# A change to a kernel

A Trainium2 kernel in raw Bass. Each change is traced through the code before it is run; then its result is given, and at the end why.

## The inputs

From the reference program:

~~~python
D_MODEL = 1024
BATCH = 1
SEQ = 256
DEPTH = 2
D_MIX = D_MODEL
CONV_W = D_MIX // 4
CONV_K = 31
POOL_W = D_MIX // 4
POOL_WINDOWS = (2, 4, 8, 16)
POOL_G = 4
POOL_GW = POOL_W // POOL_G
HEAD_DIM = 64
ATTN_W = D_MIX // 2
N_HEADS = ATTN_W // HEAD_DIM
IDX_HEADS = 4
IDX_DIM = 64
TOPK_MAX = 256
Q_BLOCK = 128
ROPE_THETA = 10000.0
PLE_DIM = 256
EPS = 1e-6
SPLITS = (CONV_W, CONV_W, CONV_W,
          POOL_W, POOL_W,
          ATTN_W, ATTN_W, ATTN_W, ATTN_W,
          IDX_HEADS * IDX_DIM, IDX_DIM, IDX_HEADS)
D_IN = 3 * CONV_W + 2 * POOL_W + 4 * ATTN_W + IDX_HEADS * IDX_DIM + IDX_DIM + IDX_HEADS
CTX_LEN = 256
GRID_W = 64
NEG_INF = -1e30
GLA_HEADS = 6
GLA_DK = 32
GLA_DV = 64
GLA_LOWRANK = 16
GLA_TAU = 16.0
GLA_CHUNK = 16
ROPE_BASE = 10000.0
SC_WIDTH = 256
SC_GROUPS = 4
NA_HEADS = 6
NA_DH = 64
NA_WIN_ROWS = 8
NA_WIN_COLS = 16
FFN_DIM = 2816
GLA_QK = GLA_HEADS * GLA_DK
GLA_V = GLA_HEADS * GLA_DV
NA_W = NA_HEADS * NA_DH
_drawn_inputs = setup_inputs
def setup_inputs(seed=0):
    out = dict(first_inputs(seed))
    for name, value in second_inputs(seed + 1).items():
        if name != "x":
            out[name + "_2"] = value
    return out
def setup_inputs(seed=0):
    import zlib
    import numpy as np
    out = dict(_drawn_inputs(seed))
    spreads = {}
    factors = {'conv_dw_b': 4.73,
     'conv_ln_b': 8.0,
     'conv_pw_b': 5.814,
     'pool_b': 6.271,
     'gla_wg2_fw_2': 2.916,
     'gla_bg_fw_2': 8.0,
     'gla_wg2_bw_2': 2.872,
     'gla_bg_bw_2': 8.0,
     'gla_norm_g_2': 6.386,
     'sc_conv_b_2': 8.0,
     'na_rpb_2': 64.0,
     'ffn_conv_b_2': 7.119,
     'norm_ffn_g_2': 2.962}
    for name, (base, spread) in spreads.items():
        noise = np.random.default_rng([zlib.crc32(name.encode()), seed]).standard_normal(out[name].shape)
        drawn = base * np.exp(spread * noise) if base else spread * noise
        out[name] = __import__('jax').numpy.asarray(drawn.astype(out[name].dtype))
    for name, factor in factors.items():
        out[name] = (out[name] * factor).astype(out[name].dtype)
    return out
~~~

## The kernel

This version passes the check below. Parts that the changes do not touch are left out, as marked.

~~~python
from contextlib import ExitStack
import numpy as np
import concourse.bass as bass
from concourse import mybir
F32 = mybir.dt.float32
F32R = mybir.dt.float32r
ALU = mybir.AluOpType
ACT = mybir.ActivationFunctionType
AX_X = mybir.AxisListType.X
P = 128
T = 256
TC = 512
TT = T // P
D = 1024
KS = D // P
DEPTH = 2
UNIT = 1024
EPS = 1e-6
CONV_W, CONV_K, POOL_W = 256, 31, 256
POOL_WINDOWS = (2, 4, 8, 16)
HD, NH1 = 64, 8
IDXH = 4
# ... lines 23 to 26 left out
Z1 = {n: TILES1.index(n) for n in TILES1}
# ... lines 28 to 33 left out
NAH = 6
FFN = 2816
FT = FFN // P
# ... lines 37 to 41 left out
Z2 = {n: TILES2.index(n) for n in TILES2}
NZ2 = len(TILES2)
LAT_ONLY = ("nq", "r", "scb", "scc", "scx")
VW = 384
def param_columns():
    cols, at = {}, 0
    def add(name, n):
# ... lines 49 to 64 left out
ROW_U = 4
ROW_TILES = 12
def unit_widths():
    w, plain = [], []
    def add(widths):
        w.extend(widths)
        plain.extend([False] * len(widths))
    def rows(n):
        w.extend([UNIT] * (n * ROW_U))
        plain.extend([True] * (n * ROW_U))
    for _ in range(DEPTH):
# ... lines 76 to 105 left out
def build(nc, ws, prm, cc, c1, c2, xt, ptin, mat1, bv1, wgp, nab, out):
    with ExitStack() as ctx:
        sems = {}
        def S(name):
            if name not in sems:
                sems[name] = ctx.enter_context(nc.semaphore(name))
            return sems[name]
        def sb(stack, name, shape, dt=F32):
            return stack.enter_context(nc.sbuf_tensor(name, shape, dt))
        X = sb(ctx, "X", [P, KS, TC])
# ... lines 116 to 126 left out
        def cst(name):
            a, n = CC[name]
            return CST[:, a:a + n]
# ... lines 130 to 132 left out
        st = ExitStack()
        K1 = sb(st, "K1", [P, NC1])
        Z = sb(st, "Z", [P, NZ1, T])
        V1 = sb(st, "V1", [P, TT, 512])
# ... lines 137 to 141 left out
        WI = sb(st, "WI", [P, TT, IDXH])
        RL = sb(st, "RL", [P, 2, T])
# ... lines 144 to 153 stand in the diff
        CT = sb(st, "CT", [P, 2, T])
# ... lines 155 to 161 left out
        MS1 = sb(st, "MS1", [P, 4, T])
        st.close()
        mix = ExitStack()
# ... lines 165 to 170 stand in the diff
        GTA = sb(st, "GTA", [P, 4, VW])
        KQ = sb(st, "KQ", [P, 2, TC])
        BM = sb(st, "BM", [P, 2, 6])
        BC = sb(st, "BC", [P, 2, TC])
# ... lines 175 to 191 stand in the diff
        st = ExitStack()
        SQ2 = sb(st, "SQ2", [P, KS, TC])
        TB2 = sb(st, "TB2", [P, KS, TC])
        MS2 = sb(st, "MS2", [P, 4, TC])
        st.close()
        st = ExitStack()
# ... lines 198 to 202 left out
        bank = [ctx.enter_context(nc.psum_tensor(f"bank{i}", [P, 512], F32)) for i in range(8)]
# ... lines 204 to 209 left out
        def bc(ap, n):
            return ap.unsqueeze(1).broadcast_to([ap.shape[0], n, ap.shape[1]])
        def bl(ap, n):
            return ap.unsqueeze(2).broadcast_to([ap.shape[0], ap.shape[1], n])
        def half(h):
            return slice(64 * (h % 2), 64 * (h % 2) + 64)
# ... lines 216 to 225 left out
        class Side:
            def __init__(self, eng, name):
                self.eng, self.name, self.seen, self.u, self.tile = eng, name, {}, 0, 0
            def nth(self, name, k=1):
                self.seen[name] = self.seen.get(name, 0) + k
                return self.seen[name]
# ... lines 232 to 243 stand in the diff
        def _(sp):
# ... lines 245 to 252 left out
            sp.wait_ge(S("x_new"), KS * (DEPTH + 2))
# ... lines 254 to 256 left out
        def _(pool):
# ... lines 258 to 265 left out
            for l in range(DEPTH):
# ... lines 267 to 271 left out
                if l == 0:
                    pool.dma_start(X[:, :, T:TC], xt[:, :, T:TC]).then_inc(S("ld_ctx"), 16)
                pool.wait_ge(S("z_freed"), me.nth("z_freed", 18))
                nc.gpsimd.tensor_copy(PP[:, :, 16:], Z[:, Z1["pin"]:Z1["pin"] + 2, :]).then_inc(S("pool_chain"), 1)
                pool.wait_ge(S("pool_chain"), me.nth("pool_chain"))
                for j in range(4):
                    s = PP[:] if j == 0 else PS[:, j - 1, :, :]
                    nc.gpsimd.tensor_tensor(PS[:, j, :, 16:], s[:, :, 16:], s[:, :, 16 - (1 << j):16 + T - (1 << j)],
                                            ALU.add).then_inc(S("pool_chain"), 1)
# ... lines 281 to 288 left out
                nc.gpsimd.tensor_tensor(PD[:], PD[:], PP[:, :, 16:], ALU.subtract).then_inc(S("pool_ready"), 1)
# ... lines 290 to 296 stand in the diff
                pool.dma_start(K2[:], c2).then_inc(S("ld_c2"), 16)
                pool.dma_start(WG[:], wgp[l]).then_inc(S("ld_c2"), 16)
                pool.wait_ge(S("g_ready"), me.nth("g_ready", 4))
                for i in range(2 * GH):
# ... lines 301 to 303 left out
                    g = GT[:, :, d * 192 + h * GDK:d * 192 + (h + 1) * GDK]
# ... lines 305 to 316 stand in the diff
        def _(pe):
            me = Side(pe, "pe")
            held, made = {}, {}
            def read_by(b, freed):
                made[freed] = made.get(freed, 0) + 1
                held[b] = (S(freed), made[freed])
# ... lines 323 to 328 left out
            def rows(b, s0=0, s1=KS):
                if s0 == 0 and b in held:
                    pe.wait_ge(*held[b])
                for s in range(s0, s1):
                    u = me.u
                    if s % 2 == 0:
                        pe.wait_ge(S(f"raw{u % RAW}"), 16 * (u // RAW + 1))
                    ins = nc.tensor.matmul(bank[b][0:2, :], CV2[:, s, :], RAWB[:, u % RAW, (s % 2) * 512:(s % 2 + 1) * 512],
                                           start=(s == 0), stop=(s == KS - 1))
                    if s % 2 == 1:
                        ins.then_inc(S("unit_done"), 1)
                        me.u += 1
            def columns(b):
                pe.wait_ge(S("rows_copied"), me.nth("rows_copied"))
                for j in range(4):
                    ins = nc.tensor.matmul(bank[b][:, 2 * j:2 * j + 2], ROWS[:, j * P:(j + 1) * P], cst("ident")[0:2, 0:2],
                                           start=True, stop=True)
                ins.then_inc(S("cols_ready"), 1)
                read_by(b, "mod_done")
# ... lines 348 to 390 left out
            def stats(n, sq, p0=0, p1=KS // 2):
                if p0 == 0 and 4 in held:
                    pe.wait_ge(*held[4])
                for p in range(p0, p1):
# ... lines 395 to 399 left out
                    else:
                        ins.then_inc(S("ms_ready"), 1)
                        read_by(4, "ms_eps")
            def stats_behind(m, n, sq):
                if m in (5, 7):
# ... lines 405 to 444 stand in the diff
                rows(5)
                if l == 0:
                    stats(T, Y1)
                rows(6)
                columns(5)
# ... lines 450 to 459 left out
                def index(i):
                    qt, h, b = i // IDXH, i % IDXH, 6 + i % 2
                    nk = P * (qt + 1)
# ... lines 463 to 468 left out
                for t in range(NZ1):
# ... lines 470 to 475 left out
                    if t == 16:
# ... lines 477 to 479 left out
                        for qt in range(TT):
                            if 6 + qt in held:
                                pe.wait_ge(*held[6 + qt])
# ... lines 483 to 489 left out
                        index(2 * (t - 17) + 1)
# ... lines 491 to 505 stand in the diff
                    if 5 in held:
                        pe.wait_ge(*held[5])
                    for k in range(2):
                        ins = nc.tensor.matmul(bank[5][:, 0:T], cst("ones256"), src[:, k, :], start=(k == 0), stop=(k == 1))
# ... lines 510 to 524 stand in the diff
                        pe.wait_ge(*held[2 + m])
# ... lines 526 to 528 left out
                    read_by(2 + m, "pw_freed")
# ... lines 530 to 568 left out
            for l in range(DEPTH):
# ... lines 570 to 653 left out
                for h in range(GH):
# ... lines 655 to 705 left out
                    if uc:
                        for t in range(2):
                            ins = nc.tensor.matmul(bank[b][r, T:TC], V2[:, 2 + t, vh], AF[:, 1, t, :],
                                                   start=(t == 0), stop=(t == 1))
                    ins.then_inc(S("gpv_done"), 1)
                    if h % 2 == 1:
                        read_by(b, "og_read")
# ... lines 713 to 732 stand in the diff
                    stats_behind(m, n, SQ2)
                if uc:
                    rows(5)
                    rows(6)
# ... lines 737 to 745 left out
        def _(act):
            me = Side(act, "act")
            split = 0
            def A(out, in_, func=ACT.Copy, **kw):
                return nc.scalar.activation(out, in_, func, **kw)
# ... lines 751 to 780 left out
            def copy_rows(b, u):
                act.wait_ge(S("unit_done"), u)
                if made_rows[0] > 0:
                    act.wait_ge(S("cols_ready"), me.nth("cols_ready"))
                made_rows[0] += 1
                A(ROWS[:], bank[b][0:2, :]).then_inc(S("rows_copied"), 1)
# ... lines 787 to 809 left out
            def split_hi(n, src, o, given, slabs=range(KS)):
# ... lines 811 to 833 stand in the diff
            act.dma_start(PRM[:], prm).then_inc(S("ld_prm"), 16)
# ... lines 835 to 838 left out
            for l in range(DEPTH):
# ... lines 840 to 849 left out
                for t in range(NZ1):
                    unit()
                    A(Z[:, t, :], bank[me.next_tile()][:, 0:T], ACT.Identity, bias=prm_col(f"bin{l}", t)).then_inc(S("z_freed"), 1)
                    if t == 4:
                        act.wait_ge(S("z_freed"), me.nth("z_freed", 5))
                        A(SG[:], Z[:, Z1["glu"]:Z1["glu"] + 2, :], ACT.Sigmoid).then_inc(S("glu_ready"), 1)
                    if t == 16:
                        for qt in range(TT):
                            act.wait_ge(S("wi_ready"), me.nth("wi_ready"))
                            A(WI[:, qt, :], bank[6 + qt][:, 0:IDXH]).then_inc(S("wi_freed"), 1)
                    if 17 <= t < 21:
                        for i in (2 * (t - 17), 2 * (t - 17) + 1):
                            nk = P * (i // IDXH + 1)
# ... lines 863 to 865 left out
                            A(RL[:, i % 2, 0:nk], bank[6 + i % 2][:, 0:nk], ACT.Relu, scale=HD ** -0.5).then_inc(S("idx_freed"), 1)
                    if t == 22:
                        act.wait_ge(S("rl_used"), me.nth("rl_used", 2))
                    if t == 24:
                        act.wait_ge(S("z_freed"), me.nth("z_freed", 20))
                        A(GT1[:, 0:2, :], Z[:, Z1["cgate"]:Z1["cgate"] + 2, :], ACT.Silu)
                        A(GT1[:, 2:4, :], Z[:, Z1["pgate"]:Z1["pgate"] + 2, :], ACT.Silu)
                        A(GT1[:, 4:6, :], Z[:, Z1["agate"]:Z1["agate"] + 2, :], ACT.Silu)
                act.wait_ge(S("z_freed"), me.nth("z_freed", NZ1 - 25))
# ... lines 875 to 888 stand in the diff
                    A(Y1[:, 2 + m, :], bank[2 + m][:, 0:T], ACT.Identity, bias=PB[:, m:m + 1],
                      scale=prm_col(f"pools{l}", m)).then_inc(S("pw_freed"), 1)
# ... lines 891 to 897 left out
                for m in range(2):
                    act.wait_ge(S("pw_ready"), me.nth("pw_ready"))
                    A(Y1[:, m, :], bank[m][:, 0:T], ACT.Identity, bias=prm_col(f"pwb{l}", m)).then_inc(S("pw_freed"), 1)
# ... lines 901 to 934 left out
            for l in range(DEPTH):
# ... lines 936 to 1033 left out
                        output_hi(h // 2 - 2)
                act.wait_ge(S("gpv_done"), me.nth("gpv_done"))
                A(OM[:, 0, 0:n], bank[6 + (GH // 2 - 1) % 2][:, 0:n], ACT.Square).then_inc(S("osq_ready"), 1)
                output_hi(GH // 2 - 2)
                def end_of_gated(i):
                    if i == 2:
                        guess(OM[:, 1, 0:n], OM[:, 2, 0:n], "oms_eps")
                        act.wait_ge(S("sc_ready"), me.nth("sc_ready", 2))
                        for k in range(2):
                            A(NHI[:, 3 + k, 0:n], ZB[:, Z2["scx"] + k, 0:n]).then_inc(S("xh_ready"), 1)
                    if i == 5:
# ... lines 1045 to 1057 stand in the diff
                guess(MS2[:, 0, 0:n], MS2[:, 2, 0:n], "ms_eps")
                if uc:
                    plain(2 * ROW_U)
# ... lines 1061 to 1067 left out
                for p in range(FT + 2):
                    if p < FT:
                        for w in range(2):
# ... lines 1071 to 1074 left out
                            A(CF[:, w, p % 3, 0:n], bank[me.next_tile()][:, 0:n], ACT.Identity,
                              bias=prm_col(f"fb{l}", j), scale=prm_col(f"fw{l}", 2 * FT + j)).then_inc(S("centre_ready"), 1)
# ... lines 1077 to 1086 left out
        def _(dve):
# ... lines 1088 to 1112 left out
            def rsqrt(m, g, t, out):
                dve.wait_ge(S("rs_guess"), me.nth("rs_guess"))
                for o in (g, out):
                    V.scalar_tensor_tensor(t, m, -0.5, g, ALU.mult, ALU.mult).then_inc(S("dve_chain"), 1)
                    dve.wait_ge(S("dve_chain"), me.nth("dve_chain"))
                    V.tensor_tensor(t, t, g, ALU.mult).then_inc(S("dve_chain"), 1)
                    dve.wait_ge(S("dve_chain"), me.nth("dve_chain"))
                    V.scalar_tensor_tensor(o, t, 1.5, g, ALU.add, ALU.mult).then_inc(S("dve_chain"), 1)
                    dve.wait_ge(S("dve_chain"), me.nth("dve_chain"))
            def stats(n, ms):
                dve.wait_ge(S("ms_ready"), me.nth("ms_ready"))
                V.tensor_scalar(ms[:, 0, 0:n], bank[4][:, 0:n], EPS, None, ALU.add).then_inc(S("ms_eps"), 1)
                rsqrt(ms[:, 0, 0:n], ms[:, 2, 0:n], ms[:, 1, 0:n], ms[:, 3, 0:n])
            def split_lo(n, src, o, done, slabs=range(KS)):
                for s in slabs:
                    dve.wait_ge(S("xh_ready"), me.nth("xh_ready"))
                    V.tensor_tensor(NLO[:, s, o:o + n], src[:, s, 0:n], NHI[:, s, o:o + n].bitcast(F32), ALU.subtract).then_inc(S(done), 1)
            def modulation(b):
                l, first = taken[0] // ROW_TILES, 4 * (taken[0] % ROW_TILES)
                taken[0] += 1
                dve.wait_ge(S("cols_ready"), me.nth("cols_ready"))
# ... lines 1134 to 1163 stand in the diff
            dve.wait_ge(S("dve_chain"), me.nth("dve_chain"))
            dve.wait_ge(S("ld_c1"), 16)
            for l in range(DEPTH):
# ... lines 1167 to 1176 left out
                for t in range(TT):
                    V.tensor_tensor(V1[:, t, :], bank[t][:], BV[:], ALU.add).then_inc(S("v_freed"), 1)
# ... lines 1179 to 1191 left out
                def index(i):
                    qt, h = i // IDXH, i % IDXH
                    nk = P * (qt + 1)
# ... lines 1195 to 1202 left out
                def topk(qt, r0, r1):
                    nk = P * (qt + 1)
                    sc, causal = SC[:, qt, 0:nk], c1v("causal")[:, qt * T:qt * T + nk]
                    if r0 == 0:
                        V.tensor_tensor(sc, sc, causal, ALU.add).then_inc(S("dve_chain"), 1)
# ... lines 1208 to 1214 left out
                        V.tensor_scalar(MB[:, qt, 0:nk], sc, -2.0e38, -1.0e30, ALU.is_gt, ALU.mult).then_inc(S("dve_chain"), 1)
                        dve.wait_ge(S("dve_chain"), me.nth("dve_chain"))
                        V.tensor_tensor(MB[:, qt, 0:nk], MB[:, qt, 0:nk], causal, ALU.add).then_inc(S("dve_chain"), 1)
# ... lines 1218 to 1232 left out
                for t in range(NZ1):
# ... lines 1234 to 1248 left out
                    if t == 17:
                        dve.wait_ge(S("wi_freed"), me.nth("wi_freed", TT))
# ... lines 1251 to 1266 left out
                plain(3 * ROW_U)
# ... lines 1268 to 1283 stand in the diff
                dve.wait_ge(S("o_freed"), me.nth("o_freed", 4))
                dve.wait_ge(S("pw_freed"), me.nth("pw_freed", 2))
                for m in range(2, KS):
                    V.tensor_tensor(Y1[:, m, :], Y1[:, m, :] if m < 4 else OB[:, m - 4, :], GT1[:, m, :], ALU.mult).then_inc(S("y_ready"), 1)
# ... lines 1288 to 1295 left out
                V.tensor_tensor(PLEH[:, 1, :, :], PIN[:], PLEH[:, 0, :, :].bitcast(F32), ALU.subtract).then_inc(S("ple_split"), 1)
                for m in range(KS):
                    unit()
                    V.tensor_tensor(X[:, m, 0:T], X[:, m, 0:T], bank[me.next_tile()][:, 0:T], ALU.add).then_inc(S("wo_freed"), 1)
# ... lines 1300 to 1310 left out
                    V.tensor_tensor(Y1[:, m, :], Y1[:, m, :], SG[:, m % 2, :], ALU.mult).then_inc(S("dve_chain"), 1)
# ... lines 1312 to 1352 left out
            for l in range(DEPTH):
# ... lines 1354 to 1377 left out
                    V.tensor_tensor(a, a, x, ALU.mult).then_inc(S("dve_chain"), 1)
                    dve.wait_ge(S("dve_chain"), me.nth("dve_chain"))
                    w = [prm_col(f"scw{l}", 2 * tap + k) for tap in range(3)]
                    V.tensor_scalar(x, a, w[1], prm_col(f"scbias{l}", k), ALU.mult, ALU.add).then_inc(S("dve_chain"), 1)
                    dve.wait_ge(S("dve_chain"), me.nth("dve_chain"))
                    a, y = seq(a, n), seq(x, n)
                    V.scalar_tensor_tensor(y[:, :, 1:], a[:, :, :-1], w[0], y[:, :, 1:], ALU.mult, ALU.add).then_inc(S("dve_chain"), 1)
                    dve.wait_ge(S("dve_chain"), me.nth("dve_chain"))
                    V.scalar_tensor_tensor(y[:, :, :-1], a[:, :, 1:], w[2], y[:, :, :-1], ALU.mult, ALU.add).then_inc(S("dve_chain"), 1)
# ... lines 1387 to 1466 left out
                for h in range(GH):
# ... lines 1468 to 1483 left out
                    for q in range(2 if uc else 1):
                        dve.wait_ge(S("a_ready"), me.nth("a_ready"))
                        V.tensor_tensor(AM[:], bank[4 + q][:], c2v("mask"), ALU.mult).then_inc(S("am_read"), 1)
                        dve.wait_ge(S("am_read"), me.nth("am_read"))
                        o = AF[:, q, :, :].rearrange("p a (b t) -> p (a b) t", t=P)[:, 0:4:3, :]
                        V.tensor_tensor(o, AM[:, 0:T].rearrange("p (a t) -> p a t", t=P),
                                        AM[:, T:].rearrange("p (a t) -> p a t", t=P), ALU.add).then_inc(S("af_ready"), 1)
# ... lines 1491 to 1501 left out
                dve.wait_ge(S("gpv_done"), me.nth("gpv_done"))
                output(GH // 2 - 1)
                output_lo(GH // 2 - 2)
                def end_of_gated(i):
                    if i == 1:
                        output_eps()
                    if i == 3:
                        for k in range(2):
                            dve.wait_ge(S("xh_ready"), me.nth("xh_ready"))
                            V.tensor_tensor(NLO[:, 3 + k, 0:n], ZB[:, Z2["scx"] + k, 0:n], NHI[:, 3 + k, 0:n].bitcast(F32),
                                            ALU.subtract).then_inc(S("y_split"), 1)
                    if i == 4:
# ... lines 1514 to 1533 stand in the diff
                                    ALU.subtract).then_inc(S("y_split"), 1)
# ... lines 1535 to 1543 left out
                for p in range(FT + 2):
                    if uc and p == 2:
                        modulation(6)
                    if p < FT:
                        for w in range(2):
# ... lines 1549 to 1553 left out
                            V.scalar_tensor_tensor(y[:, :, 1:], b[:, :, :-1], prm_col(f"fw{l}", j),
                                                   y[:, :, 1:], ALU.mult, ALU.add).then_inc(S("dve_chain"), 1)
# ... lines 1556 to 1597 left out
def columns2():
    o = np.cumsum([0, 192, 192, 384, 16, 16, 384, 256, 256, 256, 384, 384, 384])
    q, k, v, lf, lb, r, sb_, sc_, sx, nq, nk, nv = o[:12]
# ... lines 1601 to 1670 left out
def kernel(**inp):
# ... lines 1672 to 1687 left out
    def rows(n):
        nonlocal taken
        for _ in range(n):
            l, c = taken // ROW_TILES, taken % ROW_TILES * 512
            put(tm_units(a["w_ada_2"][l][:, c:c + 512]))
            taken += 1
# ... lines 1694 to 1751 left out
    nab = np.where(inside, a["na_rpb_2"][:, :, dr, dc], f(-1.0e30)).astype(f)
    nab = np.ascontiguousarray(nab.reshape(DEPTH, NAH, TT, P, T).transpose(0, 1, 3, 2, 4))
# ... lines 1754 to 1767 left out
~~~

## The check

Each version is built for the chip and then run in the instruction-level simulator with its race detector on. The run must end, and the outputs must be finite and agree with the reference within bounds. A version can fail by a data race, a semaphore race, a deadlock, NaN or inf, wrong values, a read of memory that it has not written, or a refusal by the build. The simulator fills memory that was never written with NaN and refuses most reads of bytes that still belong to an earlier tile.

## Change 1, to the kernel above

~~~diff
--- before.py
+++ after.py
@@ -144,10 +144,9 @@
         SC = sb(st, "SC", [P, TT, T])
         MB = sb(st, "MB", [P, TT, T])
         M8 = sb(st, "M8", [P, 8])
-        L1 = sb(st, "L1", [P, 3, T])
-        P1 = sb(st, "P1", [P, 3, T])
-        PT1 = sb(st, "PT1", [P, 2, T])
-        ST1 = sb(st, "ST1", [P, 3, 4])
+        L1 = sb(st, "L1", [P, 3, 2, T])
+        PT1 = sb(st, "PT1", [P, 2, 2, T])
+        ST1 = sb(st, "ST1", [P, 3, 4, 2])
         OB = sb(st, "OB", [P, 4, T])
         UP = sb(st, "UP", [P, 2, CONV_K - 1 + T])
         CV = sb(st, "CV", [P, 2, T])
@@ -165,6 +164,8 @@
         K2 = sb(mix, "K2", [P, NC2])
         ZB = sb(mix, "ZB", [P, NZ2, TC])
         V2 = sb(mix, "V2", [P, 4, 2 * VW])
+        AM = sb(mix, "AM", [P, TC])
+        OM = sb(mix, "OM", [P, 3, TC])
         st = ExitStack()
         WG = sb(st, "WG", [64, 192])
         GT = sb(st, "GT", [P, 4, VW])
@@ -175,17 +176,14 @@
         EX = sb(st, "EX", [P, 1280])
         EY = sb(st, "EY", [P, 2, 1280])
         E0 = sb(st, "E0", [64, TC])
-        AM = sb(st, "AM", [P, TC])
         AF = sb(st, "AF", [P, 2, 2, T])
         A0 = sb(st, "A0", [P, 2, T])
-        OM = sb(st, "OM", [P, 3, TC])
         st.close()
         st = ExitStack()
-        NB = sb(st, "NB", [P, 2, TT, TC])
-        L2 = sb(st, "L2", [P, 3, TC])
-        P2 = sb(st, "P2", [P, 3, TC])
-        PT2 = sb(st, "PT2", [P, 2, TC])
-        ST2 = sb(st, "ST2", [P, 3, 4])
+        NB = sb(st, "NB", [P, 2, 2, TT, TC])
+        L2 = sb(st, "L2", [P, 3, 2, TC])
+        PT2 = sb(st, "PT2", [P, 2, 2, TC])
+        ST2 = sb(st, "ST2", [P, 3, 4, 2])
         OY = sb(st, "OY", [P, 3, TC])
         st.close()
         mix.close()
@@ -232,12 +230,12 @@
             def next_tile(self):
                 self.tile += 1
                 return (self.tile - 1) % 4
-        ITEMS1 = [(h, qt, P * (qt + 1), False) for h in range(NH1) for qt in range(TT)]
+        ITEMS1 = [(pr, qt, P * (qt + 1), False) for pr in range(NH1 // 2) for qt in range(TT)]
         def items2(uc):
-            return [(h, qt, T if own else TC, own) for h in range(NAH) for own in ((False, True) if uc else (False,))
+            return [(pr, qt, T if own else TC, own) for pr in range(NAH // 2) for own in ((False, True) if uc else (False,))
                     for qt in range(TT)]
         def ends_pair(it, uc=False):
-            return it[0] % 2 == 1 and it[1] == TT - 1 and it[3] == uc
+            return it[1] == TT - 1 and it[3] == uc
         SH1, SC1, G1, SH2, SC2, G2 = (KS * i for i in range(6))
         block = ctx.enter_context(nc.Block())
         @block.sync
@@ -290,7 +288,7 @@
                 pool.wait_ge(S("pool_ready"), me.nth("pool_ready"))
                 pool.wait_ge(S("z_freed"), me.nth("z_freed", NZ1 - 18))
             pool.wait_ge(S("x_split"), me.nth("x_split", KS * DEPTH))
-            pool.wait_ge(S("s_freed"), me.nth("s_freed", len(ITEMS1) * DEPTH))
+            pool.wait_ge(S("s_freed"), me.nth("s_freed", 2 * len(ITEMS1) * DEPTH))
             pool.wait_ge(S("y_split"), me.nth("y_split", KS * DEPTH))
             for l in range(DEPTH):
                 pool.wait_ge(S("x_split"), me.nth("x_split", KS))
@@ -305,12 +303,14 @@
                     nc.gpsimd.tensor_copy(gates4(i), g.unsqueeze(2).broadcast_to([P, 4, NCH, GDK])).then_inc(S("g4_ready"), 1)
                 pool.wait_ge(S("b_ready"), me.nth("b_ready", 3))
                 pool.wait_ge(S("gpv_done"), me.nth("gpv_done", GH))
-                per_head = TT * (2 if l < DEPTH - 1 else 1)
-                for h in range(NAH):
-                    if h >= 2:
-                        pool.wait_ge(S("s_freed"), me.nth("s_freed", per_head))
-                    pool.dma_start(NB[:, h % 2, :, 0:T], nab[l, h]).then_inc(S(f"ld_nb{h % 2}"), 16)
-                pool.wait_ge(S("s_freed"), me.nth("s_freed", 2 * per_head))
+                nc.gpsimd.memset(NB[:, :, :, :, T:], 0.0).then_inc(S("nb_zeroed"), 1)
+                per_pair = 2 * TT * (2 if l < DEPTH - 1 else 1)
+                for pr in range(NAH // 2):
+                    if pr >= 2:
+                        pool.wait_ge(S("s_freed"), me.nth("s_freed", per_pair))
+                    for e in range(2):
+                        pool.dma_start(NB[:, pr % 2, e, :, 0:T], nab[l, 2 * pr + e]).then_inc(S(f"ld_nb{pr % 2}"), 16)
+                pool.wait_ge(S("s_freed"), me.nth("s_freed", 2 * per_pair))
                 pool.wait_ge(S("y_split"), me.nth("y_split", KS))
                 pool.wait_ge(S("x_split"), me.nth("x_split", KS))
         @block.tensor
@@ -405,40 +405,47 @@
                     stats(n, sq, (m - 5) // 2, (m - 3) // 2)
                 if m == 7:
                     stats(n, sq, 2)
-            def attention(items, score, p, out, uc=False, between=None):
+            def attention(items, score, p, pt_bank, out, uc=False, between=None):
                 n = len(items)
                 for i in range(n + 3):
                     if i < n:
-                        if i % 2 in held:
-                            pe.wait_ge(*held[i % 2])
-                        score(items[i], bank[i % 2]).then_inc(S("s_ready"), 1)
-                        read_by(i % 2, "s_freed")
+                        for e in range(2):
+                            b = 2 * (i % 2) + e
+                            if b in held:
+                                pe.wait_ge(*held[b])
+                        for e in range(2):
+                            b = 2 * (i % 2) + e
+                            ins = score(items[i], e, bank[b])
+                            read_by(b, "s_freed")
+                        ins.then_inc(S("s_ready"), 1)
                     if between is not None:
                         between(i)
                     if 2 <= i < n + 2:
                         j = i - 2
-                        b = 2 + j % 2
-                        pe.wait_ge(S("p_ready"), me.nth("p_ready"))
-                        if b in held:
-                            pe.wait_ge(*held[b])
-                        for k in range(items[j][2] // P):
-                            ins = nc.tensor.transpose(bank[b][:, k * P:(k + 1) * P], p[:, j % 3, k * P:(k + 1) * P], cst("ident"))
-                        ins.then_inc(S("pt_ready"), 1)
-                        read_by(b, "pt_freed")
+                        nk = items[j][2]
+                        for e in range(2):
+                            pe.wait_ge(S("p_ready"), me.nth("p_ready"))
+                            b, c0 = pt_bank(e)
+                            if b in held and (e == 0 or c0 == 0):
+                                pe.wait_ge(*held[b])
+                            for k in range(nk // P):
+                                ins = nc.tensor.transpose(bank[b][:, c0 + k * P:c0 + (k + 1) * P], p[:, j % 3, e, k * P:(k + 1) * P], cst("ident"))
+                            if c0 == 0 and pt_bank(1)[1] > 0:
+                                continue
+                            ins.then_inc(S("pt_ready"), 1)
+                            read_by(b, "pt_freed")
                     if i >= 3:
                         j = i - 3
-                        h, qt, nk, own = it = items[j]
-                        b = 6 + (h // 2) % 2
-                        pe.wait_ge(S("pt_freed"), me.nth("pt_freed"))
-                        if h % 2 == 0 and qt == 0 and not own:
+                        it = items[j]
+                        b = 6 + it[0] % 2
+                        pe.wait_ge(S("pt_freed"), me.nth("pt_freed", 1 if pt_bank(1)[1] > 0 else 2))
+                        if it[1] == 0 and not it[3]:
                             if b in held:
                                 pe.wait_ge(*held[b])
                         ins = out(j, it, bank[b])
+                        ins.then_inc(S("pv_done"), 1)
                         if ends_pair(it, uc):
-                            ins.then_inc(S("pv_done"), 1)
                             read_by(b, "o_freed")
-                        else:
-                            ins.then_inc(S("pv_done"), 1)
             pe.wait_ge(S("ld_cst"), 16)
             pe.wait_ge(S("c_ready"), me.nth("c_ready"))
             for l in range(DEPTH):
@@ -491,15 +498,17 @@
                 pe.wait_ge(S("ld_p1"), 16 * (3 * l + 3))
                 pe.wait_ge(S("z_freed"), me.nth("z_freed", NZ1 - 16))
                 pe.wait_ge(S("rope_done"), me.nth("rope_done"))
-                def score1(it, bk):
-                    h, qt, nk, _ = it
-                    return nc.tensor.matmul(bk[:, 0:nk], Z[half(h), Z1["q"] + h // 2, qt * P:(qt + 1) * P],
-                                            Z[half(h), Z1["k"] + h // 2, 0:nk], start=True, stop=True)
+                def score1(it, e, bk):
+                    pr, qt, nk, _ = it
+                    return nc.tensor.matmul(bk[:, 0:nk], Z[half(e), Z1["q"] + pr, qt * P:(qt + 1) * P],
+                                            Z[half(e), Z1["k"] + pr, 0:nk], start=True, stop=True)
                 def pv1(j, it, bk):
-                    h, qt, nk, _ = it
+                    pr, qt, nk, _ = it
                     for kt in range(nk // P):
-                        ins = nc.tensor.matmul(bk[half(h), qt * P:(qt + 1) * P], V1[:, kt, h * HD:(h + 1) * HD],
-                                               PT1[:, j % 2, kt * P:(kt + 1) * P], start=(kt == 0), stop=(kt == nk // P - 1))
+                        for e in range(2):
+                            h = 2 * pr + e
+                            ins = nc.tensor.matmul(bk[half(e), qt * P:(qt + 1) * P], V1[:, kt, h * HD:(h + 1) * HD],
+                                                   PT1[:, j % 2, e, kt * P:(kt + 1) * P], start=(kt == 0), stop=(kt == nk // P - 1))
                     return ins
                 def channel_mean(src, given, freed):
                     pe.wait_ge(S(given), me.nth(given))
@@ -510,15 +519,16 @@
                     ins.then_inc(S("cstat_ready"), 1)
                     read_by(5, freed)
                 def beside(i):
-                    if i < 2 * KS:
-                        rows(5 - i // KS, i % KS, i % KS + 1)
+                    if i < 4:
+                        rows(5, 2 * i, 2 * i + 2)
+                    if i == 6:
+                        columns(5)
+                    if i == 8:
+                        channel_mean(CV, "conv_ready", "xc_ready")
                     if i == 10:
-                        columns(5)
-                    if i == 12:
-                        channel_mean(CV, "conv_ready", "xc_ready")
-                    if i == 15:
                         channel_mean(CT, "conv_sq", "cvar_eps")
-                attention(ITEMS1, score1, P1, pv1, between=beside)
+                attention(ITEMS1, score1, L1, lambda e: (4, e * T), pv1, between=beside)
+                rows(4)
                 pe.wait_ge(S("pool_ready"), me.nth("pool_ready"))
                 for m in range(2):
                     if 2 + m in held:
@@ -713,20 +723,22 @@
                     elif h > 0:
                         output_mean()
                 output_mean()
-                def score2(it, bk):
-                    h, qt, nk, own = it
+                def score2(it, e, bk):
+                    pr, qt, nk, own = it
                     o = T if own else 0
-                    return nc.tensor.matmul(bk[:, 0:nk], ZB[half(h), Z2["nq"] + h // 2, o + qt * P:o + (qt + 1) * P],
-                                            ZB[half(h), Z2["nk"] + h // 2, o:TC], start=True, stop=True)
+                    return nc.tensor.matmul(bk[:, 0:nk], ZB[half(e), Z2["nq"] + pr, o + qt * P:o + (qt + 1) * P],
+                                            ZB[half(e), Z2["nk"] + pr, o:TC], start=True, stop=True)
                 def pv2(j, it, bk):
-                    h, qt, nk, own = it
+                    pr, qt, nk, own = it
                     o, k0 = (T, 2) if own else (0, 0)
                     for kt in range(nk // P):
-                        ins = nc.tensor.matmul(bk[half(h), o + qt * P:o + (qt + 1) * P],
-                                               V2[:, k0 + kt, VW + h * 64:VW + (h + 1) * 64],
-                                               PT2[:, j % 2, kt * P:(kt + 1) * P], start=(kt == 0), stop=(kt == nk // P - 1))
+                        for e in range(2):
+                            h = 2 * pr + e
+                            ins = nc.tensor.matmul(bk[half(e), o + qt * P:o + (qt + 1) * P],
+                                                   V2[:, k0 + kt, VW + h * 64:VW + (h + 1) * 64],
+                                                   PT2[:, j % 2, e, kt * P:(kt + 1) * P], start=(kt == 0), stop=(kt == nk // P - 1))
                     return ins
-                attention(items2(uc), score2, P2, pv2, uc)
+                attention(items2(uc), score2, L2, lambda e: (4 + e, 0), pv2, uc)
                 pe.wait_ge(S("y_split"), me.nth("y_split", 5))
                 for m in range(KS):
                     fm(KS, n, rhs, "wo_freed", "y_split" if m == 0 else None, 5)
@@ -811,23 +823,30 @@
                 for s in slabs:
                     act.wait_ge(S(given), me.nth(given))
                     A(NHI[:, s, o:o + n], src[:, s, 0:n]).then_inc(S("xh_ready"), 1)
-            def softmax(items, lbuf, pbuf, ptbuf, stb, scale, done, between=None):
+            def softmax(items, lbuf, ptbuf, stb, scale, done, together, between=None):
                 n = len(items)
                 for i in range(n + 2):
                     if i < n:
                         k, nk = i % 3, items[i][2]
                         act.wait_ge(S("l_ready"), me.nth("l_ready"))
-                        A(pbuf[:, k, 0:nk], lbuf[:, k, 0:nk], ACT.Exp, bias=stb[:, k, 1:2], scale=scale,
-                          accum_out=stb[:, k, 2:3]).then_inc(S("e_ready"), 1)
+                        for e in range(2):
+                            A(lbuf[:, k, e, 0:nk], lbuf[:, k, e, 0:nk], ACT.Exp, bias=stb[:, k, 1, e:e + 1], scale=scale,
+                              accum_out=stb[:, k, 2, e:e + 1]).then_inc(S("e_ready"), 1)
                     if between is not None:
                         between(i)
                     if i >= 2:
                         j = i - 2
-                        act.wait_ge(S("pt_ready"), me.nth("pt_ready"))
+                        nk = items[j][2]
                         if j >= 2:
                             act.wait_ge(S("pv_done"), me.nth("pv_done"))
                             done(items[j - 2])
-                        A(ptbuf[:, j % 2, 0:items[j][2]], bank[2 + j % 2][:, 0:items[j][2]]).then_inc(S("pt_freed"), 1)
+                        if together:
+                            act.wait_ge(S("pt_ready"), me.nth("pt_ready"))
+                            A(ptbuf[:, j % 2, :, 0:nk], bank[4][:].rearrange("p (e t) -> p e t", e=2)[:, :, 0:nk]).then_inc(S("pt_freed"), 1)
+                        else:
+                            for e in range(2):
+                                act.wait_ge(S("pt_ready"), me.nth("pt_ready"))
+                                A(ptbuf[:, j % 2, e, 0:nk], bank[4 + e][:, 0:nk]).then_inc(S("pt_freed"), 1)
                 for j in (n - 2, n - 1):
                     act.wait_ge(S("pv_done"), me.nth("pv_done"))
                     done(items[j])
@@ -875,14 +894,14 @@
                 A(GT1[:, 6:8, :], Z[:, Z1["agate"] + 2:Z1["agate"] + 4, :], ACT.Silu).then_inc(S("silu_ready"), 1)
                 def done1(it):
                     if ends_pair(it):
-                        A(OB[:, it[0] // 2, :], bank[6 + (it[0] // 2) % 2][:, 0:T]).then_inc(S("o_freed"), 1)
+                        A(OB[:, it[0], :], bank[6 + it[0] % 2][:, 0:T]).then_inc(S("o_freed"), 1)
                 def beside(i):
+                    if i == 5:
+                        copy_rows(5, me.u + ROW_U)
                     if i == 9:
-                        copy_rows(5, me.u + ROW_U)
-                    if i == 13:
                         act.wait_ge(S("xc_ready"), me.nth("xc_ready"))
                         A(CT[:], CV[:], ACT.Square).then_inc(S("conv_sq"), 1)
-                softmax(ITEMS1, L1, P1, PT1, ST1, HD ** -0.5, done1, beside)
+                softmax(ITEMS1, L1, PT1, ST1, HD ** -0.5, done1, True, beside)
                 guess(MS1[:, 0, :], MS1[:, 2, :], "cvar_eps")
                 for m in range(2):
                     act.wait_ge(S("pw_ready"), me.nth("pw_ready"))
@@ -1045,13 +1064,13 @@
                         output_hi(GH // 2 - 1)
                 def done2(it):
                     if ends_pair(it, uc):
-                        k = it[0] // 2
+                        k = it[0]
                         A(OY[:, k, 0:n], bank[6 + k % 2][:, 0:n]).then_inc(S("o_freed"), 1)
                         act.wait_ge(S("o_freed"), me.nth("o_freed"))
                         A(NHI[:, 5 + k, 0:n], OY[:, k, 0:n]).then_inc(S("xh_ready"), 1)
                 if l == 0:
                     act.wait_ge(S("o_freed"), me.nth("o_freed", 4 * DEPTH))
-                softmax(items2(uc), L2, P2, PT2, ST2, 1.0, done2, end_of_gated)
+                softmax(items2(uc), L2, PT2, ST2, 1.0, done2, False, end_of_gated)
                 ahead()
                 act.wait_ge(S("y_split"), me.nth("y_split", KS))
                 residual(n, 1, SQ2)
@@ -1134,30 +1153,31 @@
                 V.tensor_tensor(MOD[:, l, first:first + 4, :], bank[b][:, 0:8].rearrange("p (j c) -> p j c", c=2),
                                 bl(prm_col(f"bada{l}", first, 4), 2), ALU.add).then_inc(S("mod_done"), 1)
             taken = [0]
-            def softmax(items, bias, lbuf, pbuf, stb, scale, between=None):
+            def softmax(items, bias, lbuf, stb, scale, together, between=None):
                 n = len(items)
                 for i in range(n + 1):
                     if i < n:
                         k, nk = i % 3, items[i][2]
-                        b = bias(items[i])
+                        if i >= 3:
+                            dve.wait_ge(S("pt_ready"), me.nth("pt_ready", 1 if together else 2))
                         dve.wait_ge(S("s_ready"), me.nth("s_ready"))
-                        if b is None:
-                            V.tensor_copy(lbuf[:, k, 0:nk], bank[i % 2][:, 0:nk])
-                            V.reduce_max(stb[:, k, 0:1], bank[i % 2][:, 0:nk], AX_X).then_inc(S("s_freed"), 1)
-                        else:
-                            V.tensor_tensor_reduce(out=lbuf[:, k, 0:nk], in0=bank[i % 2][:, 0:nk], in1=b, scale=1.0,
-                                                   scalar=-3.0e38, op0=ALU.add, op1=ALU.max,
-                                                   accum_out=stb[:, k, 0:1]).then_inc(S("s_freed"), 1)
-                        dve.wait_ge(S("s_freed"), me.nth("s_freed"))
-                        V.tensor_scalar(stb[:, k, 1:2], stb[:, k, 0:1], -scale, None, ALU.mult).then_inc(S("l_ready"), 1)
+                        for e in range(2):
+                            V.tensor_tensor_reduce(out=lbuf[:, k, e, 0:nk], in0=bank[2 * (i % 2) + e][:, 0:nk], in1=bias(items[i], e),
+                                                   scale=1.0, scalar=-3.0e38, op0=ALU.add, op1=ALU.max,
+                                                   accum_out=stb[:, k, 0, e:e + 1]).then_inc(S("s_freed"), 1)
+                        dve.wait_ge(S("s_freed"), me.nth("s_freed", 2))
+                        V.tensor_scalar(stb[:, k, 1, :], stb[:, k, 0, :], -scale, None, ALU.mult).then_inc(S("l_ready"), 1)
                         if between is not None:
                             between(i)
                     if i >= 1:
                         k, nk = (i - 1) % 3, items[i - 1][2]
-                        dve.wait_ge(S("e_ready"), me.nth("e_ready"))
-                        V.reciprocal(stb[:, k, 3:4], stb[:, k, 2:3]).then_inc(S("dve_chain"), 1)
+                        dve.wait_ge(S("e_ready"), me.nth("e_ready", 2))
+                        V.reciprocal(stb[:, k, 3, :], stb[:, k, 2, :]).then_inc(S("dve_chain"), 1)
                         dve.wait_ge(S("dve_chain"), me.nth("dve_chain"))
-                        V.tensor_scalar(pbuf[:, k, 0:nk], pbuf[:, k, 0:nk], stb[:, k, 3:4], None, ALU.mult).then_inc(S("p_ready"), 1)
+                        for e in range(2):
+                            V.tensor_scalar(lbuf[:, k, e, 0:nk], lbuf[:, k, e, 0:nk], stb[:, k, 3, e:e + 1], None,
+                                            ALU.mult).then_inc(S("p_ready"), 1)
+                me.nth("pt_ready", min(3, n) * (1 if together else 2))
             dve.wait_ge(S("ld_prm"), 16)
             dve.wait_ge(S("ld_x"), 16)
             V.memset(UP[:, :, 0:CONV_K - 1], 0.0).then_inc(S("dve_chain"), 1)
@@ -1268,16 +1288,14 @@
                 def beside(i):
                     if i < 7:
                         taps(min(CONV_K, TAPS_LEFT + 2 * i), min(CONV_K, TAPS_LEFT + 2 * i + 2))
-                    if i == 11:
+                    if i == 7:
                         modulation(5)
-                    if i == 13:
-                        dve.wait_ge(S("cstat_ready"), me.nth("cstat_ready"))
-                        V.tensor_tensor(CV[:], CV[:], bc(bank[5][:, 0:T], 2), ALU.subtract).then_inc(S("xc_ready"), 1)
-                        dve.wait_ge(S("xc_ready"), me.nth("xc_ready"))
-                    if i == 15:
-                        dve.wait_ge(S("cstat_ready"), me.nth("cstat_ready"))
-                        V.tensor_scalar(MS1[:, 0, :], bank[5][:, 0:T], EPS, None, ALU.add).then_inc(S("cvar_eps"), 1)
-                softmax(ITEMS1, lambda it: MB[:, it[1], 0:it[2]], L1, P1, ST1, HD ** -0.5, beside)
+                softmax(ITEMS1, lambda it, e: MB[:, it[1], 0:it[2]], L1, ST1, HD ** -0.5, True, beside)
+                dve.wait_ge(S("cstat_ready"), me.nth("cstat_ready"))
+                V.tensor_tensor(CV[:], CV[:], bc(bank[5][:, 0:T], 2), ALU.subtract).then_inc(S("xc_ready"), 1)
+                dve.wait_ge(S("xc_ready"), me.nth("xc_ready"))
+                dve.wait_ge(S("cstat_ready"), me.nth("cstat_ready"))
+                V.tensor_scalar(MS1[:, 0, :], bank[5][:, 0:T], EPS, None, ALU.add).then_inc(S("cvar_eps"), 1)
                 rsqrt(MS1[:, 0, :], MS1[:, 2, :], MS1[:, 1, :], MS1[:, 3, :])
                 V.tensor_tensor(CV[:], CV[:], bc(MS1[:, 3, :], 2), ALU.mult).then_inc(S("cn_ready"), 1)
                 dve.wait_ge(S("silu_ready"), me.nth("silu_ready"))
@@ -1514,20 +1532,18 @@
                         output_norm(GH // 2 - 1)
                     if i == 6:
                         output_lo(GH // 2 - 1)
-                V.memset(NB[:, :, :, T:], 0.0).then_inc(S("dve_chain"), 1)
-                dve.wait_ge(S("dve_chain"), me.nth("dve_chain"))
-                half_loads = [0, 0]
-                def bias2(it):
-                    h, qt, nk, own = it
+                dve.wait_ge(S("nb_zeroed"), l + 1)
+                def bias2(it, e):
+                    pr, qt, nk, own = it
                     if own:
-                        return None
-                    if qt == 0:
-                        half_loads[h % 2] += 1
-                        dve.wait_ge(S(f"ld_nb{h % 2}"), 16 * (NAH // 2 * l + half_loads[h % 2]))
-                    return NB[:, h % 2, qt, :]
+                        return NB[:, pr % 2, e, qt, T:TC]
+                    if qt == 0 and e == 0:
+                        loaded = (2, 1)[pr % 2] * l + pr // 2 + 1
+                        dve.wait_ge(S(f"ld_nb{pr % 2}"), 32 * loaded)
+                    return NB[:, pr % 2, e, qt, :]
                 if l == 0:
-                    me.seen["s_freed"] = len(ITEMS1) * DEPTH
-                softmax(items2(uc), bias2, L2, P2, ST2, 1.0, end_of_gated)
+                    me.seen["s_freed"] = 2 * len(ITEMS1) * DEPTH
+                softmax(items2(uc), bias2, L2, ST2, 1.0, False, end_of_gated)
                 for k in range(3):
                     dve.wait_ge(S("xh_ready"), me.nth("xh_ready"))
                     V.tensor_tensor(NLO[:, 5 + k, 0:n], OY[:, k, 0:n], NHI[:, 5 + k, 0:n].bitcast(F32),
~~~

### Trace

1. Hunks in order.
 - L1/L2 hold the pair (`[P,3,2,...]`), P1/P2 go, PT1/PT2 and NB double, and ST1/ST2 gain a last axis.
 - AM and OM move from the gated stack to `mix`.
 - Items become pairs: `ITEMS1` has 8; `items2` has 12 with uc and 6 without.
 - Pool: `s_freed` counts, an NB memset with `nb_zeroed`, two DMAs per pair on `ld_nb0/1`.
 - PE `attention`: scores in banks 0-3, transposes in bank 4 (phase 1) or 4 and 5 (phase 2), outputs in 6/7. `beside` is rescheduled and `rows(4)` comes after attention.
 - ACT `softmax`: Exp in place, a joint or split PT copy, new `beside` trips, pair-indexed `done`.
 - DVE `softmax`: in place, a `pt_ready` wait, `bias2` from NB, conv statistics moved after the loop.

2. Space. The gated stack is now WG 768, GT 6144, GTA 6144, KQ 4096, BM 48, BC 4096, EX 5120, EY 10240, E0 2048, AF 4096, A0 2048: 44848 bytes. The attention stack is NB 16384, L2 12288, PT2 8192, ST2 96, OY 6144: 43104. AM and OM add 8192 to `mix`, so the mixer peak is 53040, as before. Phase 1 grows by about 2 KiB; the full total cannot be formed from the printed lines. OM no longer overlaps the attention tiles, so `end_of_gated` may use it beside attention.

3. NB. Does the memset run over live gated data? It follows `pool.wait_ge(S("gpv_done"), me.nth("gpv_done", GH))`, and the last head's PV is behind DVE's `af_ready`, hence behind DVE's reads of KQ. It writes columns T: onward while the DMAs write 0:T, so the two are disjoint. DVE waits `nb_zeroed >= l + 1`, one increment per layer. Each pair gives 32 on its semaphore; slot 0 waits 32, 64, then 96, 128, and slot 1 waits 32, 64. Both DMAs must be complete for each value, which agrees with the Trainium skill on DMA completion: only the full count proves landing. Pair 2 is loaded after `per_pair` increments, 8 with uc and 4 without. This closes.

4. PE and PSUM, phase 1. Item 0 uses banks 0,1, item 1 banks 2,3, item 2 again 0,1. `read_by` gives 2i+1 and 2i+2 on `s_freed`, matched by DVE's two reductions. One `s_ready` on the e=1 matmul covers e=0, since the Trainium skill's TensorE page states that matmuls complete in program order. Bank 4 takes columns 0:256 and 256:512, with one `pt_ready` and one `pt_freed`. The interleaved PV groups write partitions 0-63 and 64-127 of one bank; `start` clears per bank × quadrant according to the PSUM page, so neither clears the other's bits.

5. In-place L buffer. At i=3 DVE overwrites slot 0, whose probabilities PE transposes. It first waits for one item of `pt_ready`, item 0. For n=8 the loop consumes 5 and the closing `me.nth("pt_ready", min(3, n) * ...)` books 3 more, total 8. Phase 2 doubles both counts. DVE i=7 needs the transpose of item 4, on PE trip 6, which needs only `p_ready` from DVE trip 5. No cycle.

6. Phase 1 `beside`. PE trips 0-3 issue the eight slabs of `rows(5)`; ACT copies at 5; PE makes columns at 6; DVE takes them at 7; PE means CV at 8. DVE's subtraction is now after its loop, whose tail needs only Exp of item 7. ACT trip 9 waits `xc_ready`, squares, and PE trip 10 takes `conv_sq`. PE trip 8 does not wait on DVE's later code, so the order resolves. `rows(4)` then waits for the last `pt_freed`.

7. Phase 2 `between` calls. Are all trips still reached? In DVE `softmax`, the call
 `if between is not None:` / `between(i)`
 is inside `if i < n:`. `end_of_gated` on DVE acts at 1, 3, 4 and finally
 `if i == 6:` / `output_lo(GH // 2 - 1)`.
 With uc, n=12 and trip 6 exists. In the last layer, Pool's `2 if l < DEPTH - 1 else 1` shows there are no own items, so n = 3·2 = 6. DVE's calls are i = 0..5. Trip 6 is only the tail, outside the guarded block. Formerly six heads gave n=12 there too. The last gated pair's `output_lo` is therefore never issued in layer 1.

8. Does the ACT counterpart also vanish? ACT calls `between(i)` outside its `i < n`, over range(8), and its `if i == 5:` leads to `output_hi(GH // 2 - 1)`. So ACT still publishes that high part. The body of `output_lo` is left out. The printed scheme pairs every high part with a DVE `xh_ready` wait and a `y_split`: scx fills slots 3,4, OY slots 5-7, and the three gated pairs must be slots 0-2, making `KS` = 8.

9. Consequence on `xh_ready`. ACT's layer order is gated 0, gated 1, scx 0, scx 1, gated 2 (trip 5, before `done2` of pair 0), OY 0, OY 1, OY 2: eight. Without `output_lo`, DVE has booked four when it reaches the closing loop `for k in range(3): dve.wait_ge(S("xh_ready"), me.nth("xh_ready"))`. It therefore waits for the 5th, 6th and 7th increments where OY 0-2 are the 6th, 7th and 8th. For k=2 the wait is met by OY 1.

10. Timing of that access. Pair 1 ends with item 3, so `done2` runs at ACT trip 7 (j=5, j-2=3), before ACT copies item 5's transposes. DVE's loop needs only Exp of item 5, so it is free by then. It reads `OY[:, 2, 0:n]` and `NHI[:, 7, 0:n]`, while ACT writes both only after the last `pv_done`. No printed wait orders the read and the writes. The k=0 and k=1 reads are short by one increment likewise.

11. Further on, `y_split` reaches 7 of 8 for the layer. PE's wait of 5 followed by one for each of slabs 5-7 can never complete, so a hang also stands behind the race.

12. Weighing. The buffer rotation, banks and NB counts close. The fault is the lost DVE trip 6 when n=6. Its earliest effect is the unordered access to OY and NHI between DVE and ACT; the missing `y_split` would stop PE afterwards. The forecast is a data race reported first, with the hang as the close alternative, since `output_lo` itself is unseen.

Verdict before the run: it fails with a data race (chance of passing: 4 in 100).

### Result

The version failed with a data race.

~~~text
RaceCondition: Single-core race (core 0)
READ(OY) without proper synchronization with prior op WRITE(OY) which is Activation instruction #982, but this READ is only synchronized with Activation instructions through #981.
Prior Instruction I-12787 : ACT Activation wait:S[pv_done]>=30 out=[dt.float32@OY_set:[[1536, 128], [1, 256]]] in=[dt.float32@bank6_set:[[512, 128], [1, 256]], 0, 1, 0] func=ActivationFunctionType.Copy  update:S[o_freed]++1
Current Instruction I-16357 : DVE TensorTensor wait:S[xh_ready]>=85 out=[dt.float32r@NLO_set+2560:[[4096, 128], [1, 256]]] in=[dt.float32@OY_set:[[1536, 128], [1, 256]], dt.float32@NHI_set+2560:[[4096, 128], [1, 256]]] op=AluOpType.subtract  update:S[y_split]++1
~~~

## Trying a fix

Steps 7 to 9 found this fault. `NLO_set+2560` is slot 5, so the READ is `k` = 0 in the last layer; its `xh_ready>=85` stops at Activation #981, before #982 writes `OY`. The repair must make DVE's trip 6 call `between`, as ACT's loop already does.

~~~diff
--- before.py
+++ after.py
@@ -1168,6 +1168,6 @@
                         dve.wait_ge(S("s_freed"), me.nth("s_freed", 2))
                         V.tensor_scalar(stb[:, k, 1, :], stb[:, k, 0, :], -scale, None, ALU.mult).then_inc(S("l_ready"), 1)
-                        if between is not None:
-                            between(i)
+                    if between is not None:
+                        between(i)
                     if i >= 1:
                         k, nk = (i - 1) % 3, items[i - 1][2]
~~~

With `n` = 6 the tail trip now issues `output_lo(GH // 2 - 1)`, which likely books the missing `xh_ready` and `y_split`; the `OY` reads then wait for their own increments. ACT's trip 5 publishes that high part without needing DVE's tail, so no cycle arises. Phase 1's extra trip 8 matches no branch of `beside`. With twelve items the order is unchanged. The remaining risk is a fault later in the last layer that the race hid. Chance of passing: 88 in 100.

The patched version passed the check.

The pass confirms that the missing trip 6 caused the race, and no later fault in the last layer showed; the patched version was not run on a chip. That `output_lo` books `xh_ready` and `y_split` was inferred, since its body stands in left-out lines, and the pass supports it. Moving the two lines of the `between` call cures the fault and gives up nothing: pairs, in-place buffers and the callbacks' trip indices stay. The word "must" before the patch was too strict: issuing `output_lo` on an earlier trip that exists might also restore the booking.

## Why change 1 failed

DVE's running count on `xh_ready` stands for the intended ACT write only while DVE books each earlier increment. One skipped consumer makes every later wait one short. Before the change the last layer's six heads gave 12 items, so trip 6 lay inside `if i < n:`.

A chip can meet the fault too: the architecture page of the Trainium skill says engines synchronise only through semaphores, and DVE could read `OY` before it is written.

The trace in hindsight. The forecast was right. Steps 7 and 9 decided it. Step 2 has one slip that does not affect the verdict: laid out in the printed order, the old OM began about 46,900 bytes into the gated stack and the old attention stack ended at about 30,800, so its "no longer overlaps" is wrong, since OM did not overlap the attention tiles before either. Step 10 dwelt on k = 2, but also called k = 0 and k = 1 "short by one increment likewise"; the message names k = 0. Steps 8, 9 and 11 rested on the left-out body of `output_lo`; the results support the missing `xh_ready` booking. The hang of step 11 was not seen, since the race stopped the run first; the patched version ends its run, with `output_lo` issued again.

To carry over. When a change shortens an item list, compare every literal trip index in the `between` callbacks with the new shortest count, on each engine separately, since one engine may call the callback under `if i < n:` and another on tail trips too.
